# A change to a kernel

A Trainium2 kernel in Tile for eight cores. Each change is traced through the code before it is run; then its result is given, and at the end why.

## The inputs

From the reference program:

~~~python
D_MODEL = 1024
BATCH = 1
SEQ = 256
DEPTH = 2
EPS = 1e-6
MIX_DIM = D_MODEL
CONV_DIM = MIX_DIM // 2
CONV_GROUPS = 8
CONV_K = 3
LSTM_HEADS = 4
LSTM_DIM = MIX_DIM - CONV_DIM
LSTM_DH = LSTM_DIM // LSTM_HEADS
CHUNK = 128
OFF_XIN = 0
OFF_B = OFF_XIN + CONV_DIM
OFF_C = OFF_B + CONV_DIM
OFF_Q = OFF_C + CONV_DIM
OFF_K = OFF_Q + LSTM_DIM
OFF_V = OFF_K + LSTM_DIM
OFF_O = OFF_V + LSTM_DIM
OFF_IF = OFF_O + LSTM_DIM
IN_COLS = OFF_IF + 2 * LSTM_HEADS
N_MEM = 256
X_HEADS = 4
X_DH = D_MODEL // X_HEADS
P_HEADS = 8
N_KEYS = 128
N_EXPERTS = N_KEYS * N_KEYS
P_QDIM = 256
P_HALF = P_QDIM // 2
TOPK = 16
PEER_BLOCK = 128
kernel_name = 'hybrid_conv_mlstm_peer_block'
_drawn_inputs = setup_float32
def setup_float32(seed: int = 0) -> dict:
    key = jax.random.key(0)
    ks = jax.random.split(key, 24)
    def nrm(k, shape, scale):
        return jax.random.normal(k, shape, jnp.float32) * scale
    x = nrm(ks[0], (BATCH, SEQ, D_MODEL), 1.0)
    mem = nrm(ks[1], (BATCH, N_MEM, D_MODEL), 1.0)
    g_mix = 1.0 + nrm(ks[2], (DEPTH, D_MODEL), 0.02)
    w_in = nrm(ks[3], (DEPTH, D_MODEL, IN_COLS), D_MODEL ** -0.5)
    b_i = nrm(ks[4], (DEPTH, LSTM_HEADS), 0.1)
    b_f = 3.0 + nrm(ks[5], (DEPTH, LSTM_HEADS), 0.1)
    b_if = jnp.concatenate([b_i, b_f], axis=-1)
    conv_w = nrm(ks[6], (DEPTH, CONV_K, CONV_DIM), CONV_K ** -0.5)
    conv_b = nrm(ks[7], (DEPTH, CONV_DIM), 0.02)
    g_head = 1.0 + nrm(ks[8], (DEPTH, LSTM_DIM), 0.02)
    w_out = nrm(ks[9], (DEPTH, MIX_DIM, D_MODEL), MIX_DIM ** -0.5)
    g_xattn = 1.0 + nrm(ks[10], (DEPTH, D_MODEL), 0.02)
    g_mem = 1.0 + nrm(ks[11], (DEPTH, D_MODEL), 0.02)
    w_xq = nrm(ks[12], (DEPTH, D_MODEL, D_MODEL), D_MODEL ** -0.5)
    w_xk = nrm(ks[13], (DEPTH, D_MODEL, D_MODEL), D_MODEL ** -0.5)
    w_xv = nrm(ks[14], (DEPTH, D_MODEL, D_MODEL), D_MODEL ** -0.5)
    w_xo = nrm(ks[15], (DEPTH, D_MODEL, D_MODEL), D_MODEL ** -0.5)
    g_ffn = 1.0 + nrm(ks[16], (DEPTH, D_MODEL), 0.02)
    w_pq = nrm(ks[17], (DEPTH, D_MODEL, P_HEADS * P_QDIM), D_MODEL ** -0.5)
    sub_keys = nrm(ks[18], (DEPTH, P_HEADS, 2, N_KEYS, P_HALF), P_HALF ** -0.5)
    u_experts = nrm(ks[19], (DEPTH, N_EXPERTS, D_MODEL), D_MODEL ** -0.5)
    v_experts = nrm(ks[20], (DEPTH, N_EXPERTS, D_MODEL), 0.25)
    g_final = 1.0 + nrm(ks[21], (D_MODEL,), 0.02)
    return {'x': x, 'mem': mem, 'g_mix': g_mix, 'w_in': w_in, 'b_if': b_if, 'conv_w': conv_w,
            'conv_b': conv_b, 'g_head': g_head, 'w_out': w_out, 'g_xattn': g_xattn, 'g_mem': g_mem,
            'w_xq': w_xq, 'w_xk': w_xk, 'w_xv': w_xv, 'w_xo': w_xo, 'g_ffn': g_ffn, 'w_pq': w_pq,
            'sub_keys': sub_keys, 'u_experts': u_experts, 'v_experts': v_experts, 'g_final': g_final}
def setup_float32(seed=0):
    import zlib
    import numpy as np
    out = dict(_drawn_inputs(seed))
    spreads = {}
    factors = {'g_xattn': 7.31, 'g_mem': 5.779, 'g_final': 7.542, 'g_ffn': 3.146}
    for name, (base, spread) in spreads.items():
        noise = np.random.default_rng([zlib.crc32(name.encode()), seed]).standard_normal(out[name].shape)
        drawn = base * np.exp(spread * noise) if base else spread * noise
        out[name] = __import__('jax').numpy.asarray(drawn.astype(out[name].dtype))
    for name, factor in factors.items():
        out[name] = (out[name] * factor).astype(out[name].dtype)
    return out
def setup_inputs():
    return {k: jnp.asarray(v).astype(jnp.bfloat16) for k, v in setup_float32(0).items()}
~~~

## The kernel

This version passes the check below. Parts that the changes do not touch are left out, as marked.

~~~python
import concourse.bass as bass
import concourse.tile as tile
from concourse import mybir
ALL = ("core_a", "core_b", "hbm")
PAIR = ("core_a", "core_b")
BF = mybir.dt.bfloat16
F32 = mybir.dt.float32
HF = mybir.dt.float16
U32 = mybir.dt.uint32
I32 = mybir.dt.int32
OP = mybir.AluOpType
AF = mybir.ActivationFunctionType
AX = mybir.AxisListType
GROUPS = [list(range(8))]
EPS = 1e-6
T = 256
BLOCKS = [(0, 0, 1, 16), (16, 1, 1, 8), (24, 2, 2, 5), (34, 4, 4, 3), (46, 8, 8, 1)]
def input_shard_spec():
    return {
        "x": (None, None, ALL),
        "g_mix": (None, ALL),
        "g_xattn": (None, ALL),
# ... lines 23 to 37 left out
def kernel(tc, ins, outs):
    nc = tc.nc
    out = outs[0]
    V, S, P, PE, SP = nc.vector, nc.scalar, nc.gpsimd, nc.tensor, nc.sync
# ... lines 42 to 51 left out
    ):
        def ps(nm="ps"):
            return pp.tile([128, 512], F32, name=nm, tag="ps")
        def psf(nm="psf"):
            return pfl.tile([128, 512], F32, name=nm, tag="fill")
        def ptilef(nm="trf"):
            return pfl.tile([128, 1024], BF, name=nm, tag="fill")
        fillers = []
        NU = 10
        NV = 7
        def fill(ns):
            while ns > 0 and fillers:
                try:
                    ns -= next(fillers[0])
                except StopIteration:
                    fillers.pop(0)
            if ns > 0:
                warm(ns)
        def finish(gen):
            while gen in fillers:
                fill(100)
        def warm(ns):
            pw = psf("warm")
            for _ in range(max(1, int(ns) // 480)):
                PE.matmul(pw[:], lhsT=ones_bf[:], rhs=wide[:], start=True, stop=True)
        bulk = []
        def load(out, in_, depth=3):
            d = SP.dma_start(out=out, in_=in_)
            if len(bulk) >= 3:
                tc.add_manual_dep(d.ins, bulk[-depth].ins.name, mybir.DependencyInfo(mybir.DependencyClass.Sync, mybir.DependencyReason.DATA), reason="load pacing")
            bulk.append(d)
            return d
        def ptile(nm="tr", dt=BF):
            return pt.tile([128, 1024], dt, name=nm, tag="tr")
# ... lines 86 to 90 left out
        half = bass.ds(par * 128, 128)
        mhalf = bass.ds(128 - par * 128, 256)
        x_sb = cp.tile([128, 2, 128], BF, name="x_sb")
        S.dma_start(out=x_sb[:], in_=ins["x"][0].rearrange("(a p) d -> p a d", p=128))
        gmix = cp.tile([2, 128], BF, name="gmix")
        S.dma_start(out=gmix[:], in_=ins["g_mix"][:, :])
        gvec = cp.tile([32, 128], BF, name="gvec")
        V.memset(gvec[:], 0.0)
        S.dma_start(out=gvec[2:4, :], in_=ins["g_xattn"][:, :])
        S.dma_start(out=gvec[4:6, :], in_=ins["g_ffn"][:, :])
        vecs = cp.tile([64, 128], BF, name="vecs")
        V.memset(vecs[:], 0.0)
        bif_row = cp.tile([1, 2, 2], BF, name="bif_row")
        def load_vecs():
            SP.dma_start(out=bif_row[0:1], in_=ins["b_if"][:, :].rearrange("l (q h) -> l q h", h=4)[:, :, bass.ds(head, 1)].rearrange("l q o -> o l q"))
            SP.dma_start(out=gvec[6:7, :], in_=ins["g_final"][:].rearrange("(a d) -> a d", a=1))
            SP.dma_start(out=vecs[7:9, :], in_=ins["g_head"][:, :])
            SP.dma_start(out=vecs[9:15, 0:64], in_=ins["conv_w"][:, :, :].rearrange("l k c -> (l k) c"))
            SP.dma_start(out=vecs[15:17, 0:64], in_=ins["conv_b"][:, :])
            SP.dma_start(out=vecs[17:33, :], in_=ins["g_mem"][:, :].rearrange("l (k d) -> (l k) d", d=128))
        def load_kxn(pool, nm, src, n, eng, tag=None):
            t = pool.tile([128, 8, n], BF, name=nm, tag=tag or nm)
            step = 8 if n < 256 else 4
            for k in range(0, 8, step):
                load(t[:, k : k + step, :], src[k * 128 : k * 128 + step * 128, :].rearrange("(k p) n -> p k n", p=128))
            return t
        def load_win(l):
            t = wp.tile([128, 8, 712], BF, name=f"win{l}", tag="win")
# ... lines 119 to 130 left out
        def load_wo(l):
            t = wp.tile([128, 4, 128], BF, name=f"wout{l}", tag="wout")
            load(t[:], ins["w_out"][l, 512:1024, :].rearrange("(k p) n -> p k n", p=128))
            return t
        win = [None, None]
        def load_mid(l, stg):
            w = {}
            w["wk"] = load_kxn(stg, f"wk{l}", ins["w_xk"][l], 256, SP)
            w["wv"] = load_kxn(stg, f"wv{l}", ins["w_xv"][l], 256, SP)
            yield w
            w["wq"] = load_kxn(wp, f"wq{l}", ins["w_xq"][l], 256, SP, tag="wq")
            w["wxo"] = load_kxn(wp, f"wxo{l}", ins["w_xo"][l], 128, SP, tag="wxo")
            yield w
            w["wpq"] = load_kxn(stg, f"wpq{l}", ins["w_pq"][l], 256, SP)
            w["keys"] = stg.tile([128, 2, 128], BF, name=f"keys{l}")
            load(w["keys"][:], ins["sub_keys"][l, 0].rearrange("p k c -> k p c"))
            yield w
        LNEXP = "natural_log_exp_and_others"
        S.preload_act_table_set(LNEXP)
        ident = cp.tile([128, 128], BF, name="ident")
        V.memset(ident[:], 0.0)
        P.affine_select(out=ident[:], in_=ident[:], compare_op=OP.not_equal, fill=1.0, base=0, pattern=[[-1, 128]], channel_multiplier=1)
        ident16 = cp.tile([128, 128], HF, name="ident16")
        V.tensor_copy(ident16[:], ident[:])
        identf = cp.tile([128, 128], F32, name="identf")
        V.tensor_copy(identf[:], ident[:])
        onesf = cp.tile([128, 128], F32, name="onesf")
        V.memset(onesf[:], 1.0)
        tri = cp.tile([128, 128], F32, name="tri")
        P.affine_select(out=tri[:], in_=onesf[:], compare_op=OP.is_ge, fill=0.0, base=0, pattern=[[1, 128]], channel_multiplier=-1)
        cmask = cp.tile([128, 384], BF, name="cmask")
# ... lines 162 to 164 left out
        ones_bf = cp.tile([128, 128], BF, name="ones_bf")
        V.memset(ones_bf[:], 1.0)
        wide = cp.tile([128, 512], BF, name="wide")
        V.memset(wide[:], 1.0)
        iota_i = cp.tile([128, 256], I32, name="iota_i")
        P.iota(iota_i[:], pattern=[[1, 256]], base=0, channel_multiplier=0)
        iota_bf = cp.tile([128, 128], HF, name="iota_bf")
        V.tensor_copy(iota_bf[:], iota_i[:, 0:128])
        cols = cp.tile([128, 64], F32, name="cols")
        gcols = cp.tile([128, 8], F32, name="gcols")
# ... lines 175 to 178 left out
        x0 = sp.tile([128, T], F32, name="xT", bufs=2)
        V.tensor_copy(x0[:], trx[:, 0:256])
        V.tensor_copy(gcols[:, 0:2], trx[:, 256:258])
        xT = x0[:]
        bif = cp.tile([128, 2, 2], F32, name="bif")
        taps = cp.tile([64, 6, 64], BF, name="taps")
        def make_cols():
            trv = ptile("trv")
            PE.transpose(trv[:, 0:64], vecs[:], ident[0:64, 0:64])
            PE.transpose(trv[:, 64:96], gvec[:], ident[0:32, 0:32])
            V.tensor_copy(cols[:], trv[:, 0:64])
            V.tensor_copy(gcols[:, 2:7], trv[:, 66:71])
            ps0 = ps("psbif")
            PE.matmul(ps0[:, 0:4], lhsT=ones_bf[0:1, :], rhs=bif_row[:].rearrange("p l q -> p (l q)"), start=True, stop=True)
            V.tensor_copy(bif[:].rearrange("p l q -> p (l q)"), ps0[:, 0:4])
        def make_taps():
            for i in range(6):
                V.tensor_scalar(taps[:, i, :], ident[0:64, 0:64], cols[0:64, 9 + i : 10 + i], None, OP.mult)
        iota8 = cp.tile([128, 128, 8], HF, name="iota8")
        code = cp.tile([128, 54], U32, name="code")
        def make_iotas():
            V.tensor_copy(iota8[:], iota_i[:, 0:128, None].broadcast_to([128, 128, 8]))
            code_i = iota_i[:].rearrange("p (i j) -> p i j", i=16)
            for o, i0, ni, nj in BLOCKS:
                V.tensor_copy(code[:, o : o + ni * nj].rearrange("p (i j) -> p i j", i=ni), code_i[:, i0 : i0 + ni, 0:nj].bitcast(U32))
        turn = [0]
        def broadcast(*items):
            turn[0] += 1
            with tc.collective(replica_groups=GROUPS, shared_outs=[i[0] for i in items], sems=len(items), stream=turn[0] % 4) as cc:
                incs = [cc.remote_dma_broadcast_einops(dst, src, remote_sem=sem, **{kind: pat}) for sem, (dst, src, kind, pat) in zip(cc.sems, items)]
                for sem, inc, item in zip(cc.sems, incs, items):
                    cc.wait_inc(sem, inc, acquire=[item[0]])
        epsc = cp.tile([128, 1], F32, name="epsc")
        V.memset(epsc[:], EPS)
        def rsqrt(dst, src, scale):
            S.activation(dst, src, AF.Ln, bias=epsc[:], scale=scale)
            S.activation(dst, dst, AF.Exp, scale=-0.5)
        def norm_gather(xT, gcol, nm, lo=False):
            xg = sp.tile([128, T], HF, name="xg")
            V.tensor_scalar(xg[:], xT, gcol, None, OP.mult)
            xgT = ap.tile([128, 8, T], HF, name=f"xgT_{nm}", tag="xgT", bufs=2)
            items = [(xgT[:], xg[:], "repeat", "R p f -> S p R f")]
            parts = [xgT]
            if lo:
                xl = sp.tile([128, T], HF, name="xl")
                V.scalar_tensor_tensor(xl[:], xT, gcol, xg[:], OP.mult, OP.subtract)
                xlT = ap.tile([128, 8, T], HF, name=f"xlT_{nm}", tag="xgT", bufs=2)
                items.append((xlT[:], xl[:], "repeat", "R p f -> S p R f"))
                parts.append(xlT)
            item, part = sumsq(xT)
            items.append(item)
            broadcast(*items)
            return parts, part
        def sumsq(xT):
            sq = sp.tile([128, T], HF, name="sq")
            S.activation(sq[:], xT, AF.Square)
            p1 = ps("p1")
            PE.matmul(p1[0:1, 0:T], lhsT=ones_bf[:, 0:1], rhs=sq[:], start=True, stop=True)
            row = sp.tile([1, 2, T], BF, name="ssrow")
            S.copy(row[:, 0], p1[0:1, 0:T])
            V.tensor_tensor(row[:, 1], p1[0:1, 0:T], row[:, 0], OP.subtract)
            part = sp.tile([8, 2, T], BF, name="sspart")
            return (part[:].rearrange("p h t -> p (h t)"), row[:].rearrange("p h t -> p (h t)"), "repeat", "R p f -> S (R p) f"), part
        def rstd_of(part, bc=True, halves=(0, 1), own=False):
            p2 = ps("p2")
            n = len(halves)
            if bc:
                for h in range(2):
                    PE.matmul(p2[:, 0:T], lhsT=ones_bf[0:8, :], rhs=part[:, h, :], start=(h == 0), stop=(h == 1))
            for c, a in enumerate(halves):
                for h in range(2):
                    src = part[:, h, a * 128 : a * 128 + 128] if isinstance(a, int) else part[:, h, a]
                    PE.matmul(p2[:, T + c : T + c + 1], lhsT=src, rhs=ones_bf[0:8, 0:1], start=(h == 0), stop=(h == 1))
            e = T + n
            if own:
                for h in range(2):
                    PE.matmul(p2[:, e : e + 128], lhsT=ones_bf[0:8, :], rhs=part[:, h, half], start=(h == 0), stop=(h == 1))
                e += 128
            rs = sp.tile([128, T + 130], F32, name="rs")
            o = 0 if bc else T
            rsqrt(rs[:, o:e], p2[:, o:e], 1.0 / 1024)
            return (rs[:, 0:T], rs[:, T : T + n]) + ((rs[:, T + n : e],) if own else ())
        def proj(dst, w, lo, n, parts, start=True, stop=True):
            for h, xp in enumerate(parts):
                for k in range(8):
                    PE.matmul(dst, lhsT=w[:, k, lo : lo + n], rhs=xp[:, k, :], start=(start and h == 0 and k == 0), stop=(stop and h == len(parts) - 1 and k == 7))
        def proj_t(dst, w, lo, n, parts, a):
            for h, xp in enumerate(parts):
                for k in range(8):
                    PE.matmul(dst, lhsT=xp[:, k, a * 128 : a * 128 + 128], rhs=w[:, k, lo : lo + n], start=(h == 0 and k == 0), stop=(h == len(parts) - 1 and k == 7))
        rsm = cp.tile([128, 2], F32, name="rsm")
        memT = cp.tile([128, 8, T], BF, name="memT")
        rsmb = cp.tile([128, T], F32, name="rsmb")
        def load_mem(mem_sb):
            for a in range(2):
                load(mem_sb[:, a, :], ins["mem"][0, a * 128 : a * 128 + 128, :])
        scaled = [None, None]
        def scale_mem(l):
            mg = wp.tile([128, 8, T], HF, name=f"mg{l}", tag="gs", bufs=2)
            ml = wp.tile([128, 8, T], HF, name=f"ml{l}", tag="gs", bufs=2)
            scaled[l] = mg, ml
            for k in range(8):
                gm = cols[:, 17 + 8 * l + k : 18 + 8 * l + k]
                S.activation(mg[:, k, :], memT[:, k, :], AF.Copy, scale=gm)
                V.scalar_tensor_tensor(ml[:, k, :], memT[:, k, :], gm, mg[:, k, :], OP.mult, OP.subtract)
                yield 400
        def prep_gen(l, w, dst, stg, mem_sb=None):
            if l == 0:
                ssm = cp.tile([128, 2], F32, name="ssm")
                junk = stg.tile([128, 1024], BF, name="junk", tag="wT", bufs=2)
# ... lines 289 to 292 left out
                rdiag = stg.tile([128, 2, 128], F32, name="rdiag")
# ... lines 294 to 305 left out
            if l == 0:
                yield from scale_mem(0)
            mg, ml = scaled[l]
            kT = wp.tile([128, 2, 2, T], HF, name=f"kT{l}", tag="kT")
            pk = psf("pk")
            kf = stg.tile([128, 2, T], F32, name="kf", tag="wT", bufs=2)
            for b in range(2):
                for h, xp in enumerate([mg, ml]):
                    for k in range(8):
                        PE.matmul(pk[:, b * T : b * T + T], lhsT=w["wk"][:, k, b * 128 : b * 128 + 128], rhs=xp[:, k, :], start=(h == 0 and k == 0), stop=(h == 1 and k == 7))
                    yield 1050
                V.tensor_tensor(kf[:, b], pk[:, b * T : b * T + T], rsmb[:], OP.mult)
                V.tensor_copy(kT[:, 0, b], kf[:, b])
                V.tensor_tensor(kT[:, 1, b], kf[:, b], kT[:, 0, b], OP.subtract)
            dst["k"] = kT
            pv = psf("pv")
            vh = wp.tile([128, 2, 256], HF, name=f"vh{l}", tag="vh")
            for a in range(2):
                proj_t(pv[:, a * 256 : a * 256 + 256], w["wv"], 0, 256, [mg], a)
                yield 1050
                S.activation(vh[:, a, :], pv[:, a * 256 : a * 256 + 256], AF.Copy, scale=rsm[:, a : a + 1])
            dst["v"] = vh
            kyT = stg.tile([128, 2, 128], BF, name="kyT")
            wTs = []
            for p in range(2):
# ... lines 331 to 333 left out
                wT = stg.tile([128, 1024], BF, name="wT", tag="wT", bufs=2)
# ... lines 335 to 344 left out
            wr = wp.tile([128, 8, 256], HF, name=f"wr{l}", tag="wr")
# ... lines 346 to 358 left out
        udone = [0, 0]
        def u_gen(l, uT, vt):
            uns = []
            def load_u(i):
                uns.append(usp.tile([128, 1024], BF, name="un"))
                load(uns[-1][:], ins["u_experts"][l, i * 128 : i * 128 + 128, :], 3 - l)
            for i in range(NU):
                load_u(i)
            def load_v(j):
                load(vt[:, j, :], ins["v_experts"][l, j * 128 : j * 128 + 128, :], 3 - l)
# ... lines 369 to 389 left out
        def mixer(l, xT):
# ... lines 391 to 405 left out
            gt = sp.tile([128, 2, 2], F32, name="gt")
            for a in range(2):
                V.scalar_tensor_tensor(gt[:, :, a], pv[:, bass.ds(a * 256 + 128 + head_v, 2, step=4)], rcol[:, a : a + 1], bif[:, l, :], OP.mult, OP.add)
            nf = sp.tile([128, 2], F32, name="nf")
            V.tensor_scalar(nf[:], gt[:, 1, :], -1.0, 80.0, OP.mult, OP.min)
            lf = sp.tile([128, 2], F32, name="lf")
            S.activation(lf[:], nf[:], AF.Exp)
            S.activation(lf[:], lf[:], AF.Ln, bias=1.0)
            nlf = sp.tile([128, 2], F32, name="nlf")
            V.scalar_tensor_tensor(nlf[:], gt[:, 1, :], -1.0, lf[:], OP.mult, OP.max)
            pqk = ps("pqk")
            own = [xp[:, :, half] for xp in xgT]
            proj(pqk[:, 0:128], w, 192, 128, own)
            proj(pqk[:, 256:512], w, 320, 128, xgT)
            qT = sp.tile([128, 128], HF, name="qT")
            V.scalar_tensor_tensor(qT[:], pqk[:, 0:128], 128.0 ** -0.5, rown, OP.mult, OP.mult)
            kT = sp.tile([128, T], HF, name="kTm")
            V.tensor_tensor(kT[:], pqk[:, 256:512], rstd, OP.mult)
            vv = sp.tile([128, 2, 128], HF, name="vv")
            for a in range(2):
                V.tensor_scalar(vv[:, a, :], pv[:, a * 256 : a * 256 + 128], rcol[:, a : a + 1], None, OP.mult)
            if l == 0:
                make_taps()
            pr = ps("prow")
            prb = pr[0:1, 256:512]
            for a in range(2):
                PE.matmul(pr[0:1, a * 128 : a * 128 + 128], lhsT=gt[:, 0, a : a + 1], rhs=identf[:], start=True, stop=True)
            PE.matmul(pr[0:1, 256:384], lhsT=nlf[:, 0:1], rhs=tri[:], start=True, stop=True)
            PE.matmul(pr[0:1, 384:512], lhsT=nlf[:, 0:1], rhs=onesf[:], start=True, stop=False)
            PE.matmul(pr[0:1, 384:512], lhsT=nlf[:, 1:2], rhs=tri[:], start=False, stop=True)
            nb = sp.tile([1, 256], F32, name="nb")
            S.copy(nb[:], prb)
            crow = sp.tile([1, 256], F32, name="crow")
            V.tensor_tensor(crow[:], pr[0:1, 0:256], nb[:], OP.add)
            mrow = sp.tile([1, 256], F32, name="mrow")
            V.tensor_tensor_scan(mrow[:], crow[:], crow[:], 0.0, OP.max, OP.max)
            erow = nb
            V.tensor_tensor(erow[:], nb[:], mrow[:], OP.subtract)
            nmrow = mrow
            V.tensor_scalar(nmrow[:], mrow[:], -1.0, None, OP.mult)
            V.tensor_scalar(erow[:], erow[:], 42.0, None, OP.min)
            po = ps("po")
            proj(po[:, 0:128], w, 584, 128, own)
            pcv = psf("pcv")
            proj(pcv[:, 0:256], w, 0, 128, xgT)
            pss = ps("pss")
            for a in range(2):
                PE.matmul(pss[:, a * 128 : a * 128 + 128], lhsT=kT[:, a * 128 : a * 128 + 128], rhs=qT[:], start=True, stop=True)
            pd = ps("pd")
            for a in range(2):
                PE.matmul(pd[:, 384 + a : 385 + a], lhsT=crow[:, a * 128 : a * 128 + 128], rhs=onesf[0:1, 0:1], start=True, stop=True)
            ccol = sp.tile([128, 2], F32, name="ccol")
            S.copy(ccol[:], pd[:, 384:386])
            PE.matmul(pd[:, 0:256], lhsT=ident[:], rhs=cmask[:, mhalf], start=True, stop=False)
            PE.matmul(pd[:, 0:256], lhsT=onesf[0:1, :], rhs=nmrow[:, None, half].broadcast_to([1, 2, 128]), start=False, stop=True)
            dw = sp.tile([128, 256], F32, name="dw")
            for a in range(2):
# ... lines 463 to 465 left out
            en = sp.tile([128, 128], F32, name="en")
            S.activation(en[:], pe_[:, 0:128], AF.Exp)
            zo = sp.tile([128, 128], F32, name="zo")
# ... lines 469 to 471 left out
            u1 = sp.tile([64, T], F32, name="u1")
            V.tensor_tensor(u1[:], pcv[0:64, 0:256], rstd[0:64], OP.mult)
            u2 = sp.tile([64, T], F32, name="u2")
            V.tensor_tensor(u2[:], pcv[64:128, 0:256], rstd[64:128], OP.mult)
            u = sp.tile([64, T + 2], HF, name="u")
# ... lines 477 to 480 left out
            sd = sp.tile([128, 256], HF, name="sd")
# ... lines 482 to 492 left out
            bg = sp.tile([64, T], F32, name="bg", tag="u2")
            V.tensor_tensor(bg[:], pcv[0:64, 256:512], rstd[0:64], OP.mult)
            dd = sp.tile([128, 128], F32, name="dd")
# ... lines 496 to 500 left out
            yc = sp.tile([64, T], HF, name="yc")
            V.scalar_tensor_tensor(yc[:], pcc[0:64, 0:256], cols[0:64, 15 + l : 16 + l], bg[:], OP.add, OP.mult)
            hl = sp.tile([128, 128], F32, name="hl", tag="en")
            V.tensor_tensor(hl[:], pn[:, 0:128], dd[:], OP.mult)
            hsq = sp.tile([128, 128], HF, name="hsq")
# ... lines 506 to 509 left out
            hr = sp.tile([128, 128], F32, name="hr", tag="zo")
            rsqrt(hr[:], ph[:, 0:128], 1.0 / 128)
            fill(1000)
            yl = sp.tile([128, 128], HF, name="yl")
            V.scalar_tensor_tensor(yl[:], hl[:], cols[:, 7 + l : 8 + l], hr[:], OP.mult, OP.mult)
            ycT = ap.tile([64, 8, T], HF, name=f"ycT{l}", tag="gat", bufs=2)
            ylT = ap.tile([128, 8, 128], HF, name=f"ylT{l}", tag="gat", bufs=2)
# ... lines 517 to 525 left out
            xn = sp.tile([128, T], F32, name="xT", bufs=2)
            V.tensor_tensor(xn[:], pf[:, 0:256], xT, OP.add)
            return xn[:]
        def xattn(l, xT):
            (xgT, xlT), part = norm_gather(xT, gcols[:, 2 + l : 3 + l], f"xa{l}", lo=True)
            fill(3200)
            wq = mid[l]["wq"]
            pq = ps("xq")
            for b in range(2):
                for h, xp in enumerate((xgT, xlT)):
                    for k in range(8):
                        PE.matmul(pq[:, b * 128 : b * 128 + 128], lhsT=wq[:, k, b * 128 : b * 128 + 128], rhs=xp[:, k, half], start=(h == 0 and k == 0), stop=(h == 1 and k == 7))
            fill(540)
            qh = sp.tile([128, 2, 2, 128], HF, name="qh", tag="qTk")
            S.copy(qh[:, 0].rearrange("p b t -> p (b t)"), pq[:, 0:256])
            V.tensor_tensor(qh[:, 1].rearrange("p b t -> p (b t)"), pq[:, 0:256], qh[:, 0].rearrange("p b t -> p (b t)"), OP.subtract)
            until(prep[l], "k")
            kT = prep[l]["k"]
            pss = ps("xs")
            n = 0
            for hq, hk in [(0, 0), (0, 1), (1, 0)]:
                for b in range(2):
                    PE.matmul(pss[:, 0:256], lhsT=qh[:, hq, b, :], rhs=kT[:, hk, b, :], start=(n == 0), stop=(n == 5))
                    n += 1
            _, rc = rstd_of(part, bc=False, halves=(half,))
            fill(540)
            r16 = sp.tile([128, 1], F32, name="r16")
            V.tensor_scalar(r16[:], rc, 1.0 / 16, None, OP.mult)
            mx = sp.tile([128, 1], F32, name="mx")
            V.reduce_max(mx[:], pss[:, 0:256], axis=AX.X)
            V.scalar_tensor_tensor(mx[:], mx[:], -1.0, r16[:], OP.mult, OP.mult)
            pr = sp.tile([128, 256], F32, name="pr", tag="dw")
            z = sp.tile([128, 1], F32, name="z")
            S.activation(pr[:], pss[:, 0:256], AF.Exp, bias=mx[:], scale=r16[:], accum_out=z[:])
            V.reciprocal(z[:], z[:])
            pb = sp.tile([128, 256], HF, name="pb")
            V.tensor_scalar(pb[:], pr[:], z[:], None, OP.mult)
            fill(900)
            trp = ptile("trp", HF)
            for b in range(2):
                PE.transpose(trp[:, b * 128 : b * 128 + 128], pb[:, b * 128 : b * 128 + 128], ident16[:])
            pT = sp.tile([128, 2, 128], HF, name="pT", tag="yl")
            V.tensor_copy(pT[:], trp[:, 0:256].rearrange("p (b t) -> p b t", b=2))
            until(prep[l], "v")
            vh = prep[l]["v"]
            pov = ps("xo")
            for c in range(2):
                for b in range(2):
                    PE.matmul(pov[:, c * 128 : c * 128 + 128], lhsT=vh[:, b, c * 128 : c * 128 + 128], rhs=pT[:, b, :], start=(b == 0), stop=(b == 1))
            oT = sp.tile([128, 256], HF, name="oT", tag="qT")
            V.tensor_copy(oT[:], pov[:, 0:256])
            oTa = ap.tile([128, 8, 2, 128], HF, name=f"oTa{l}", tag="gat", bufs=2)
            broadcast((oTa[:].rearrange("p r b t -> p r (b t)"), oT[:], "repeat", "R p f -> S p R f"))
            fill(2600)
            wxo = mid[l]["wxo"]
            pf = ps("xf")
            for h in range(4):
                for c in range(2):
                    PE.matmul(pf[:, 0:256], lhsT=wxo[:, 2 * h + c, :], rhs=oTa[:, 2 * h : 2 * h + 2, c, :], start=(h == 0 and c == 0), stop=(h == 3 and c == 1))
            xn = sp.tile([128, T], F32, name="xT", bufs=2)
            V.tensor_tensor(xn[:], pf[:, 0:256], xT, OP.add)
            return xn[:]
        def route(gp, l, a, pk, rcol, sc, sc2, dst):
# ... lines 589 to 591 left out
            sv = gp.tile([128, 2, 16], F32, name="sv", bufs=2)
# ... lines 593 to 601 left out
            cand = gp.tile([128, 54], F32, name="cand", bufs=2)
# ... lines 603 to 605 left out
            si_u = gp.tile([128, 2, 16], U32, name="si_u", bufs=2)
# ... lines 607 to 610 left out
            si = gp.tile([128, 2, 16], HF, name="si", bufs=2)
            V.tensor_copy(si[:], si_u[:])
            yield
            wv = gp.tile([128, 16], F32, name="wv", bufs=2)
            cnd2 = gp.tile([128, 54], F32, name="cnd2", bufs=2)
            V.max(wv[:, 0:8], cand[:])
            yield
            nmx = gp.tile([128, 1], F32, name="nmx", bufs=2)
# ... lines 619 to 624 left out
            ge = gp.tile([128, 16], F32, name="ge", bufs=2)
            gz = gp.tile([128, 1], F32, name="gz", bufs=2)
            S.activation(ge[:], wv[:], AF.Exp, bias=nmx[:], scale=rcol[:, a : a + 1], accum_out=gz[:])
            rk_u = gp.tile([128, 2, 16], U32, name="rk_u", bufs=2)
# ... lines 629 to 632 left out
            rk = gp.tile([128, 2, 16], HF, name="rk", bufs=2)
            V.tensor_copy(rk[:], rk_u[:])
            yield
            e = gp.tile([128, 2, 16, 16], HF, name="eq", bufs=1)
# ... lines 637 to 641 left out
            r48 = gp.tile([128, 3, 16], HF, name="r48", bufs=2)
# ... lines 643 to 649 left out
        def send_routes(gp, r48):
            trr = ptile("trr", HF)
            for q in range(3):
                PE.transpose(trr[0:16, q * 128 : q * 128 + 128], r48[:, q, :], ident16[:])
            rT = gp.tile([16, 3, 128], HF, name="rT", bufs=2)
            V.tensor_copy(rT[:], trr[0:16, 0:384].rearrange("p (q t) -> p q t", q=3))
            prs = gp.tile([128, 3, 16], HF, name="prs", bufs=2)
            broadcast((prs[:], rT[:], "rearrange", "R m q (S t) -> S (R m) q t"))
            return prs
        def one_hots(gp, prs, c):
            at = gp.tile([128, 128, 8], HF, name="at", tag="at", bufs=2)
            bt = gp.tile([128, 128, 8], HF, name="bt", tag="bt", bufs=2)
            q = prs[:, :, None, 8 * c : 8 * c + 8]
            V.tensor_tensor(at[:], iota8[:], q[:, 0].broadcast_to([128, 128, 8]), OP.is_equal)
            V.tensor_tensor(bt[:], iota8[:], q[:, 1].broadcast_to([128, 128, 8]), OP.is_equal)
            V.tensor_tensor(at[:], at[:], q[:, 2].broadcast_to([128, 128, 8]), OP.mult)
            return at, bt
        def gates(gs, ab, c):
            at, bt = ab
            for t4 in range(2):
                pg = ps("pg")
                for tt in range(4):
                    t = 4 * t4 + tt
                    PE.matmul(pg[:, tt * 128 : tt * 128 + 128], lhsT=bt[:, :, t], rhs=at[:, :, t], start=True, stop=True)
                o = 8 * c + 4 * t4
                S.copy(gs[:, :, :, o : o + 4].rearrange("p s i t -> p t (s i)"), pg[:].rearrange("p (t i) -> p t i", t=4))
        def peer(l, xT, gp):
# ... lines 677 to 688 left out
            hT = gp.tile([128, 8, T], HF, name="hT", tag="gr", bufs=2)
            for k in range(0, 8, 2):
                P.tensor_tensor(hT[:, k : k + 2, :], xgT[:, k : k + 2, :], rstd[:, None, :].broadcast_to([128, 2, T]), OP.mult)
            wa = gp.tile([128, 16, T], HF, name="wa")
            RAW = 2
            pas = [None] * 8
            def act_mm(i2):
                while udone[l] < 2 * i2 + 2:
                    fill(100)
                pa = psf("pa")
                src = xgT if i2 < RAW else hT
                for b in range(2):
                    i = 2 * i2 + b
                    for k in range(8):
                        PE.matmul(pa[:, b * T : b * T + T], lhsT=uT[:, k, i * 128 : i * 128 + 128], rhs=src[:, k, :], start=(k == 0), stop=(k == 7))
                pas[i2] = pa[:]
                if i2 < RAW:
                    an = gp.tile([128, 2, T], F32, name="an", tag="at", bufs=2)
                    S.copy(an[:].rearrange("p b t -> p (b t)"), pa[:])
                    P.tensor_tensor(an[:], an[:], rstd[:, None, :].broadcast_to([128, 2, T]), OP.mult)
                    pas[i2] = an[:].rearrange("p b t -> p (b t)")
            def gelu(i2):
                S.activation(wa[:, 2 * i2 : 2 * i2 + 2, :].rearrange("p i t -> p (i t)"), pas[i2], AF.Gelu)
            sc = gp.tile([128, 4, 128], F32, name="sc")
            sc2 = gp.tile([128, 2, 2, 128], F32, name="sc2")
# ... lines 714 to 725 left out
            act_mm(2)
# ... lines 727 to 736 left out
            gss = [wp.tile([128, 8, 16, 16], HF, name="gs", tag="gs", bufs=2) for _ in range(2)]
            grs = [gp.tile([128, 8, 16, 16], HF, name="gr", tag="gr", bufs=2) for _ in range(2)]
            def send_gates(a):
                broadcast((grs[a][:].rearrange("p r i t -> p r (i t)"), gss[a][:].rearrange("p s i t -> p s (i t)"), "rearrange", "R p S f -> S p R f"))
            ab = one_hots(gp, prs0, 0)
            act_mm(5)
            gates(gss[0], ab, 0)
            gelu(4)
            ab = one_hots(gp, prs0, 1)
            act_mm(6)
            gelu(5)
# ... lines 748 to 750 left out
            act_mm(7)
            gelu(6)
            gates(gss[1], ab, 0)
            ab = one_hots(gp, prs1, 1)
            gelu(7)
# ... lines 756 to 768 left out
            for a in range(2):
                od = gp.tile([128, 1024], HF, name="od", tag="at", bufs=2)
                for n in range(2):
                    pf = ps("pvo")
                    for i in range(16):
                        PE.matmul(pf[:], lhsT=wa[:, i, a * 128 : a * 128 + 128], rhs=vt[:, i, n * 512 : n * 512 + 512], start=(i == 0), stop=(i == 15))
                    if n == 0:
                        V.tensor_copy(od[:, 0:512], pf[:])
                    else:
                        S.copy(od[:, 512:1024], pf[:])
                orv = gp.tile([128, 8, 128], HF, name="orv", tag="bt", bufs=2)
                broadcast((orv[:], od[:].rearrange("p (s d) -> p s d", s=8), "rearrange", "R p S f -> S p R f"))
                orvs.append(orv)
            warm(2200)
# ... lines 783 to 786 left out
            xn = sp.tile([128, T], F32, name="xT", bufs=2)
            V.tensor_tensor(xn[:], pz[:, 0:256], xT, OP.add)
            return xn[:]
        def load_woc(l):
            t = wp.tile([64, 8, 128], BF, name=f"woc{l}", tag="woc")
            load(t[:], ins["w_out"][l, 0:512, :].rearrange("(k p) n -> p k n", p=64))
            return t
        def load_out(l):
            return dict(wo=load_wo(l), woc=load_woc(l))
        def until(dst, key):
            while key not in dst:
                fill(100)
        def new_experts(l):
            return ep.tile([128, 8, 2048], BF, name=f"uT{l}", tag="uT"), ep.tile([128, 16, 1024], BF, name=f"vt{l}", tag="vt")
        ENG = {mybir.EngineType.PE, mybir.EngineType.Activation, mybir.EngineType.DVE}
        mid, prep, experts = [None, None], [{}, {}], [None, None]
        for l in range(2):
            with tc.sbuf_pool(name=f"stage{l}", bufs=1, reuse_waits="tile") as stg:
                mem_sb = None
                if l == 0:
                    mem_sb = stg.tile([128, 2, 1024], BF, name="mem_sb")
# ... lines 808 to 835 left out
        xf = sp.tile([128, T], HF, name="xf", tag="ao")
# ... lines 837 to 840 left out
        fo = sp.tile([128, 256], HF, name="fo", tag="yl")
        V.tensor_copy(fo[:], trf[:, 0:256])
        fa = ap.tile([128, 8, 256], HF, name="fa", tag="gat", bufs=2)
        item, part = sumsq(xT)
        broadcast(item, (fa[:], fo[:], "repeat", "R p f -> S p R f"))
        _, rcol = rstd_of(part, bc=False)
        yo = ap.tile([128, 2, 8, 128], BF, name="yo", tag="xgT", bufs=2)
        for a in range(2):
# ... lines 849 to 851 left out
~~~

## The check

Each version is built for the chip and then run in the instruction-level simulator with its race detector on. The run must end, and the outputs must be finite and agree with the reference within bounds. A version can fail by a data race, a semaphore race, a deadlock, NaN or inf, wrong values, a read of memory that it has not written, or a refusal by the build. The simulator fills memory that was never written with NaN and refuses most reads of bytes that still belong to an earlier tile. Tile gives a tile its slot at its first write; tiles of one tag take their slots in the order in which the code first writes them, while other ready work may be reordered; a deadlock over slots is found when the kernel is built.

## Change 1, to the kernel above

~~~diff
--- before.py
+++ after.py
@@ -208,22 +208,30 @@
                 incs = [cc.remote_dma_broadcast_einops(dst, src, remote_sem=sem, **{kind: pat}) for sem, (dst, src, kind, pat) in zip(cc.sems, items)]
                 for sem, inc, item in zip(cc.sems, incs, items):
                     cc.wait_inc(sem, inc, acquire=[item[0]])
+        nonef = cp.tile([1, 1], F32, name="nonef")
+        V.memset(nonef[:], -1.0)
         epsc = cp.tile([128, 1], F32, name="epsc")
         V.memset(epsc[:], EPS)
         def rsqrt(dst, src, scale):
             S.activation(dst, src, AF.Ln, bias=epsc[:], scale=scale)
             S.activation(dst, dst, AF.Exp, scale=-0.5)
-        def norm_gather(xT, gcol, nm, lo=False):
+        def spread(nm, src, own):
+            dst = ap.tile([128, 8, 128 if own else T], HF, name=nm, tag="xgT", bufs=2)
+            if own:
+                src = src.rearrange("p (h t) -> p h t", h=2)[:, None].broadcast_to([128, 4, 2, 128])
+                return dst, (dst[:], src, "rearrange", "R p g h t -> (g h) p R t")
+            return dst, (dst[:], src, "repeat", "R p f -> S p R f")
+        def norm_gather(xT, gcol, nm, lo=False, own=False):
             xg = sp.tile([128, T], HF, name="xg")
             V.tensor_scalar(xg[:], xT, gcol, None, OP.mult)
-            xgT = ap.tile([128, 8, T], HF, name=f"xgT_{nm}", tag="xgT", bufs=2)
-            items = [(xgT[:], xg[:], "repeat", "R p f -> S p R f")]
+            xgT, item = spread(f"xgT_{nm}", xg[:], own)
+            items = [item]
             parts = [xgT]
             if lo:
                 xl = sp.tile([128, T], HF, name="xl")
                 V.scalar_tensor_tensor(xl[:], xT, gcol, xg[:], OP.mult, OP.subtract)
-                xlT = ap.tile([128, 8, T], HF, name=f"xlT_{nm}", tag="xgT", bufs=2)
-                items.append((xlT[:], xl[:], "repeat", "R p f -> S p R f"))
+                xlT, item = spread(f"xlT_{nm}", xl[:], own)
+                items.append(item)
                 parts.append(xlT)
             item, part = sumsq(xT)
             items.append(item)
@@ -242,22 +250,23 @@
         def rstd_of(part, bc=True, halves=(0, 1), own=False):
             p2 = ps("p2")
             n = len(halves)
-            if bc:
-                for h in range(2):
-                    PE.matmul(p2[:, 0:T], lhsT=ones_bf[0:8, :], rhs=part[:, h, :], start=(h == 0), stop=(h == 1))
+            rs = sp.tile([128, T + 130], F32, name="rs")
             for c, a in enumerate(halves):
                 for h in range(2):
                     src = part[:, h, a * 128 : a * 128 + 128] if isinstance(a, int) else part[:, h, a]
-                    PE.matmul(p2[:, T + c : T + c + 1], lhsT=src, rhs=ones_bf[0:8, 0:1], start=(h == 0), stop=(h == 1))
-            e = T + n
+                    PE.matmul(p2[:, c : c + 1], lhsT=src, rhs=ones_bf[0:8, 0:1], start=(h == 0), stop=(h == 1))
+            rsqrt(rs[:, 0:n], p2[:, 0:n], 1.0 / 1024)
+            if not bc:
+                return None, rs[:, 0:n]
+            p3 = ps("p3")
+            for h in range(2):
+                PE.matmul(p3[:, 0:T], lhsT=ones_bf[0:8, :], rhs=part[:, h, :], start=(h == 0), stop=(h == 1))
             if own:
                 for h in range(2):
-                    PE.matmul(p2[:, e : e + 128], lhsT=ones_bf[0:8, :], rhs=part[:, h, half], start=(h == 0), stop=(h == 1))
-                e += 128
-            rs = sp.tile([128, T + 130], F32, name="rs")
-            o = 0 if bc else T
-            rsqrt(rs[:, o:e], p2[:, o:e], 1.0 / 1024)
-            return (rs[:, 0:T], rs[:, T : T + n]) + ((rs[:, T + n : e],) if own else ())
+                    PE.matmul(p3[:, T : T + 128], lhsT=ones_bf[0:8, :], rhs=part[:, h, half], start=(h == 0), stop=(h == 1))
+            e = T + 128 if own else T
+            rsqrt(rs[:, 2 : 2 + e], p3[:, 0:e], 1.0 / 1024)
+            return (rs[:, 2 : 2 + T], rs[:, 0:n]) + ((rs[:, 2 + T : 2 + e],) if own else ())
         def proj(dst, w, lo, n, parts, start=True, stop=True):
             for h, xp in enumerate(parts):
                 for k in range(8):
@@ -307,23 +316,23 @@
                 yield from scale_mem(0)
             mg, ml = scaled[l]
             kT = wp.tile([128, 2, 2, T], HF, name=f"kT{l}", tag="kT")
-            pk = psf("pk")
             kf = stg.tile([128, 2, T], F32, name="kf", tag="wT", bufs=2)
             for b in range(2):
+                pk = psf("pk")
                 for h, xp in enumerate([mg, ml]):
                     for k in range(8):
-                        PE.matmul(pk[:, b * T : b * T + T], lhsT=w["wk"][:, k, b * 128 : b * 128 + 128], rhs=xp[:, k, :], start=(h == 0 and k == 0), stop=(h == 1 and k == 7))
+                        PE.matmul(pk[:, 0:T], lhsT=w["wk"][:, k, b * 128 : b * 128 + 128], rhs=xp[:, k, :], start=(h == 0 and k == 0), stop=(h == 1 and k == 7))
                     yield 1050
-                V.tensor_tensor(kf[:, b], pk[:, b * T : b * T + T], rsmb[:], OP.mult)
+                V.tensor_tensor(kf[:, b], pk[:, 0:T], rsmb[:], OP.mult)
                 V.tensor_copy(kT[:, 0, b], kf[:, b])
                 V.tensor_tensor(kT[:, 1, b], kf[:, b], kT[:, 0, b], OP.subtract)
             dst["k"] = kT
-            pv = psf("pv")
             vh = wp.tile([128, 2, 256], HF, name=f"vh{l}", tag="vh")
             for a in range(2):
-                proj_t(pv[:, a * 256 : a * 256 + 256], w["wv"], 0, 256, [mg], a)
+                pv = psf("pv")
+                proj_t(pv[:, 0:256], w["wv"], 0, 256, [mg], a)
                 yield 1050
-                S.activation(vh[:, a, :], pv[:, a * 256 : a * 256 + 256], AF.Copy, scale=rsm[:, a : a + 1])
+                S.activation(vh[:, a, :], pv[:, 0:256], AF.Copy, scale=rsm[:, a : a + 1])
             dst["v"] = vh
             kyT = stg.tile([128, 2, 128], BF, name="kyT")
             wTs = []
@@ -411,8 +420,10 @@
             lf = sp.tile([128, 2], F32, name="lf")
             S.activation(lf[:], nf[:], AF.Exp)
             S.activation(lf[:], lf[:], AF.Ln, bias=1.0)
-            nlf = sp.tile([128, 2], F32, name="nlf")
-            V.scalar_tensor_tensor(nlf[:], gt[:, 1, :], -1.0, lf[:], OP.mult, OP.max)
+            ni = sp.tile([128, 2], F32, name="ni")
+            V.tensor_scalar(ni[:], gt[:, 0, :], -1.0, None, OP.mult)
+            lsf = sp.tile([128, 2], F32, name="lsf")
+            V.scalar_tensor_tensor(lsf[:], lf[:], -1.0, gt[:, 1, :], OP.mult, OP.min)
             pqk = ps("pqk")
             own = [xp[:, :, half] for xp in xgT]
             proj(pqk[:, 0:128], w, 192, 128, own)
@@ -427,22 +438,22 @@
             if l == 0:
                 make_taps()
             pr = ps("prow")
-            prb = pr[0:1, 256:512]
-            for a in range(2):
-                PE.matmul(pr[0:1, a * 128 : a * 128 + 128], lhsT=gt[:, 0, a : a + 1], rhs=identf[:], start=True, stop=True)
-            PE.matmul(pr[0:1, 256:384], lhsT=nlf[:, 0:1], rhs=tri[:], start=True, stop=True)
-            PE.matmul(pr[0:1, 384:512], lhsT=nlf[:, 0:1], rhs=onesf[:], start=True, stop=False)
-            PE.matmul(pr[0:1, 384:512], lhsT=nlf[:, 1:2], rhs=tri[:], start=False, stop=True)
-            nb = sp.tile([1, 256], F32, name="nb")
-            S.copy(nb[:], prb)
+            for a in range(2):
+                r = pr[0:1, a * 128 : a * 128 + 128]
+                PE.matmul(r, lhsT=ni[:, a : a + 1], rhs=identf[:], start=True, stop=False)
+                if a == 1:
+                    PE.matmul(r, lhsT=lsf[:, 0:1], rhs=onesf[:], start=False, stop=False)
+                PE.matmul(r, lhsT=lsf[:, a : a + 1], rhs=tri[:], start=False, stop=True)
+            prb = ps("prb")
+            PE.matmul(prb[0:1, 0:128], lhsT=lsf[:, 0:1], rhs=tri[:], start=True, stop=True)
+            PE.matmul(prb[0:1, 128:256], lhsT=lsf[:, 0:1], rhs=onesf[:], start=True, stop=False)
+            PE.matmul(prb[0:1, 128:256], lhsT=lsf[:, 1:2], rhs=tri[:], start=False, stop=True)
             crow = sp.tile([1, 256], F32, name="crow")
-            V.tensor_tensor(crow[:], pr[0:1, 0:256], nb[:], OP.add)
-            mrow = sp.tile([1, 256], F32, name="mrow")
-            V.tensor_tensor_scan(mrow[:], crow[:], crow[:], 0.0, OP.max, OP.max)
-            erow = nb
-            V.tensor_tensor(erow[:], nb[:], mrow[:], OP.subtract)
-            nmrow = mrow
-            V.tensor_scalar(nmrow[:], mrow[:], -1.0, None, OP.mult)
+            S.copy(crow[:], pr[0:1, 0:256])
+            nmrow = sp.tile([1, 256], F32, name="mrow")
+            V.tensor_tensor_scan(nmrow[:], pr[0:1, 0:256], pr[0:1, 0:256], 0.0, OP.min, OP.min)
+            erow = sp.tile([1, 256], F32, name="nb")
+            V.tensor_tensor(erow[:], nmrow[:], prb[0:1, 0:256], OP.subtract)
             V.tensor_scalar(erow[:], erow[:], 42.0, None, OP.min)
             po = ps("po")
             proj(po[:, 0:128], w, 584, 128, own)
@@ -451,11 +462,11 @@
             pss = ps("pss")
             for a in range(2):
                 PE.matmul(pss[:, a * 128 : a * 128 + 128], lhsT=kT[:, a * 128 : a * 128 + 128], rhs=qT[:], start=True, stop=True)
+            for a in range(2):
+                PE.matmul(pss[:, 384 + a : 385 + a], lhsT=crow[:, a * 128 : a * 128 + 128], rhs=nonef[:], start=True, stop=True)
+            ccol = sp.tile([128, 2], F32, name="ccol")
+            S.copy(ccol[:], pss[:, 384:386])
             pd = ps("pd")
-            for a in range(2):
-                PE.matmul(pd[:, 384 + a : 385 + a], lhsT=crow[:, a * 128 : a * 128 + 128], rhs=onesf[0:1, 0:1], start=True, stop=True)
-            ccol = sp.tile([128, 2], F32, name="ccol")
-            S.copy(ccol[:], pd[:, 384:386])
             PE.matmul(pd[:, 0:256], lhsT=ident[:], rhs=cmask[:, mhalf], start=True, stop=False)
             PE.matmul(pd[:, 0:256], lhsT=onesf[0:1, :], rhs=nmrow[:, None, half].broadcast_to([1, 2, 128]), start=False, stop=True)
             dw = sp.tile([128, 256], F32, name="dw")
@@ -527,14 +538,14 @@
             V.tensor_tensor(xn[:], pf[:, 0:256], xT, OP.add)
             return xn[:]
         def xattn(l, xT):
-            (xgT, xlT), part = norm_gather(xT, gcols[:, 2 + l : 3 + l], f"xa{l}", lo=True)
+            (xgT, xlT), part = norm_gather(xT, gcols[:, 2 + l : 3 + l], f"xa{l}", lo=True, own=True)
             fill(3200)
             wq = mid[l]["wq"]
             pq = ps("xq")
             for b in range(2):
                 for h, xp in enumerate((xgT, xlT)):
                     for k in range(8):
-                        PE.matmul(pq[:, b * 128 : b * 128 + 128], lhsT=wq[:, k, b * 128 : b * 128 + 128], rhs=xp[:, k, half], start=(h == 0 and k == 0), stop=(h == 1 and k == 7))
+                        PE.matmul(pq[:, b * 128 : b * 128 + 128], lhsT=wq[:, k, b * 128 : b * 128 + 128], rhs=xp[:, k, :], start=(h == 0 and k == 0), stop=(h == 1 and k == 7))
             fill(540)
             qh = sp.tile([128, 2, 2, 128], HF, name="qh", tag="qTk")
             S.copy(qh[:, 0].rearrange("p b t -> p (b t)"), pq[:, 0:256])
@@ -657,8 +668,8 @@
             broadcast((prs[:], rT[:], "rearrange", "R m q (S t) -> S (R m) q t"))
             return prs
         def one_hots(gp, prs, c):
-            at = gp.tile([128, 128, 8], HF, name="at", tag="at", bufs=2)
-            bt = gp.tile([128, 128, 8], HF, name="bt", tag="bt", bufs=2)
+            at = gp.tile([128, 128, 8], HF, name="at", tag="at", bufs=3)
+            bt = gp.tile([128, 128, 8], HF, name="bt", tag="bt", bufs=3)
             q = prs[:, :, None, 8 * c : 8 * c + 8]
             V.tensor_tensor(at[:], iota8[:], q[:, 0].broadcast_to([128, 128, 8]), OP.is_equal)
             V.tensor_tensor(bt[:], iota8[:], q[:, 1].broadcast_to([128, 128, 8]), OP.is_equal)
@@ -703,7 +714,7 @@
                         PE.matmul(pa[:, b * T : b * T + T], lhsT=uT[:, k, i * 128 : i * 128 + 128], rhs=src[:, k, :], start=(k == 0), stop=(k == 7))
                 pas[i2] = pa[:]
                 if i2 < RAW:
-                    an = gp.tile([128, 2, T], F32, name="an", tag="at", bufs=2)
+                    an = gp.tile([128, 2, T], F32, name="an", tag="at", bufs=3)
                     S.copy(an[:].rearrange("p b t -> p (b t)"), pa[:])
                     P.tensor_tensor(an[:], an[:], rstd[:, None, :].broadcast_to([128, 2, T]), OP.mult)
                     pas[i2] = an[:].rearrange("p b t -> p (b t)")
@@ -723,6 +734,8 @@
                     if next(g, 1) == 1:
                         live.remove(g)
             act_mm(1)
+            while udone[l] < 16:
+                fill(100)
             act_mm(2)
             prs0 = send_routes(gp, d0[0])
             for _ in g1:
@@ -740,19 +753,19 @@
                 broadcast((grs[a][:].rearrange("p r i t -> p r (i t)"), gss[a][:].rearrange("p s i t -> p s (i t)"), "rearrange", "R p S f -> S p R f"))
             ab = one_hots(gp, prs0, 0)
             act_mm(5)
+            gelu(4)
             gates(gss[0], ab, 0)
-            gelu(4)
             ab = one_hots(gp, prs0, 1)
+            gelu(5)
             act_mm(6)
-            gelu(5)
             gates(gss[0], ab, 1)
             send_gates(0)
             ab = one_hots(gp, prs1, 0)
+            gelu(6)
             act_mm(7)
-            gelu(6)
             gates(gss[1], ab, 0)
+            gelu(7)
             ab = one_hots(gp, prs1, 1)
-            gelu(7)
             gates(gss[1], ab, 1)
             send_gates(1)
             S.preload_act_table_set(LNEXP)
@@ -767,7 +780,7 @@
                     pass
             orvs = []
             for a in range(2):
-                od = gp.tile([128, 1024], HF, name="od", tag="at", bufs=2)
+                od = gp.tile([128, 1024], HF, name="od", tag="at", bufs=3)
                 for n in range(2):
                     pf = ps("pvo")
                     for i in range(16):
@@ -776,7 +789,7 @@
                         V.tensor_copy(od[:, 0:512], pf[:])
                     else:
                         S.copy(od[:, 512:1024], pf[:])
-                orv = gp.tile([128, 8, 128], HF, name="orv", tag="bt", bufs=2)
+                orv = gp.tile([128, 8, 128], HF, name="orv", tag="bt", bufs=3)
                 broadcast((orv[:], od[:].rearrange("p (s d) -> p s d", s=8), "rearrange", "R p S f -> S p R f"))
                 orvs.append(orv)
             warm(2200)
@@ -842,7 +855,7 @@
         V.tensor_copy(fo[:], trf[:, 0:256])
         fa = ap.tile([128, 8, 256], HF, name="fa", tag="gat", bufs=2)
         item, part = sumsq(xT)
-        broadcast(item, (fa[:], fo[:], "repeat", "R p f -> S p R f"))
+        broadcast((fa[:], fo[:], "repeat", "R p f -> S p R f"), item)
         _, rcol = rstd_of(part, bc=False)
         yo = ap.tile([128, 2, 8, 128], BF, name="yo", tag="xgT", bufs=2)
         for a in range(2):
~~~

### Trace

1. The diff in order.
 a. `nonef` [1,1] F32 = -1 in `cp`.
 b. `spread`: tile of 128 or T columns under tag "xgT"; with `own`, a rearranged broadcast.
 c. `norm_gather` takes `own`.
 d. `rstd_of`: columns in `p2`, wide part in a new bank `p3`; `rs` offsets move.
 e. `prep_gen`: `pk` and `pv` become one bank per trip, tag "fill".
 f. mixer gates: `ni`, `lsf` replace `nlf`.
 g. mixer rows: `pr`, new `prb`, `crow`, `nmrow`, `erow` with signs turned.
 h. `ccol` moves from `pd` to columns 384:386 of `pss`.
 i. xattn uses `own=True` and `xp[:, k, :]`.
 j. tags "at" and "bt" go from 2 to 3 buffers.
 k. peer: loop on `udone[l] < 16`; gelu calls moved.
 l. the final broadcast lists its items in the other order.

2. `nonef` is written by `V.memset(nonef[:], -1.0)` while the kernel is being set up, before any mixer call. Its sole reader is the matmul into `pss`.

3. Shapes in `spread`: `xg` [128,256] becomes [128,2,128], then [128,1,2,128], then [128,4,2,128] with a zero step on g. The pattern "R p g h t -> (g h) p R t" has 4*2 = 8 destinations. Destination 0 is g=0,h=0 and gets tokens 0:128; destination 5 is g=2,h=1 and gets 128:256; destination 7 gets 128:256. Each receives p=128, R=8, t=128, which is the shape of `dst`.

4. Does half h match `par` of the destination? The line defining `par` is left out. xattn's printed output does fix it: `oTa[:, 2 * h : 2 * h + 2, c, :]` is read as 256 consecutive tokens, so rank 2h holds the first half and rank 2h+1 the second. Rank (g h) therefore has parity h, and the delivered tokens equal the old `xp[:, k, half]`. `xp[:, k, :]` is 128 wide, equal to `pq[:, b*128 : b*128+128]`. A source may repeat in a DMA, by the DMA page of the Trainium skill; the destination names each element once. Whether the einops helper takes "(g h)" where other calls write S is not shown; "S (R m) q t" shows grouped axes elsewhere on the right.

5. `rstd_of`, mixer case n=2, own: `rs[:, 0:2]` from `p2[:, 0:2]`; `p3[:, 0:256]` and `p3[:, 256:384]`; e=384, written to `rs[:, 2:386]`. The tile is T+130 = 386 wide, an exact fit. The returned slices are 2:258, 0:2 and 258:386: widths 256, 2, 128. In xattn `halves=(half,)`, bc=False: n=1, `rs[:, 0:1]`. Each accumulation group stops before the next starts in its bank, so a clear of written-bits spoils no open sum.

6. Can `p3` starve? `p2` is released by the two activations of the first `rsqrt`; the Ln reads it and needs nothing from `p3`. No cycle arises from this pair.

7. `prep_gen`: trip b=0 writes `pk[:, 0:T]` in 16 matmuls across two yields, then `kf[:, 0]` reads it; b=1 takes a new tile. The V and S readers come after each group, behind one yield, and need no data of a later "fill" tile, so slots likely come free. `pv` has two trips, each read by one activation. The second trip indexes `vh[:, 1, :]` with `rsm[:, 1:2]`, as before.

8. Signs. Old: nlf = max(-f, lf). New: `lsf` = min(-lf, f) = -nlf. For a=0, `pr` = -i + lsf through `tri`; for a=1, -i + the total of lsf[:,0] through `onesf` + lsf[:,1] through `tri`. With nb the old cumulative nlf, `pr` = -(i + nb) = -crow_old. `prb` = -nb. The scan with min from 0.0 gives -max(0, running max of crow_old) = -mrow_old, the old `nmrow`. `erow` = nmrow - prb = nb - mrow_old, the old value, then clamped at 42 as before. `ccol` = (-crow_old)*(-1) = crow_old.

9. Operand legality of the new Vector reads. `erow` takes `nmrow` from SBUF and `prb` from PSUM: one PSUM input. The scan `V.tensor_tensor_scan(nmrow[:], pr[0:1, 0:256], pr[0:1, 0:256], 0.0, OP.min, OP.min)` takes two tensor inputs from PSUM. The Trainium skill's PSUM page says a VectorE instruction may take at most one; given two, the second reads as zeros and no error is reported. Does that change values? With the second input zero, state = min(min(state, pr), 0). State begins at 0.0, and min never raises it, so the state is already at most 0 and the last min is idle. First element, pr=+2: 0 either way. Middle, pr=-3, state -1: -3 either way. Last, pr=+1, state -5: -5 either way. Both readings give the same row.

10. What remains of that line is a refusal by the build. The page describes the second input's silent zeros and cites no builder check for it; the printed code does not show one either. The replaced code copied one row to SBUF before its add, which fits an author avoiding two PSUM inputs. This stays an open risk, not a shown failure.

11. `S.copy(crow[:], pr...)` and the scan read the same bank from two engines. Could they collide? Semaphores are generated by Tile, which orders any two engines' accesses to one bank of a tensor. The later write of `pss` columns 384:386 follows completed groups on other columns; start clears bits only, and the data of columns 0:256 stay for `sd`. The operands `crow` [1,128] and `nonef` [1,1] share partition 0, both F32.

12. PSUM slots in mixer: `prb` is read by `erow`, which depends on `pr` only, so `pr` and `prb` are both released without any need for `po`, `pcv`, `pss` or `pd`. `pd` becomes shorter-lived. `pss` already lived until `sd` (its reading lines are left out). No new circular hold is seen.

13. Tags "at" and "bt": `one_hots`, `an`, `od` and `orv` all now say 3, so no size disagreement in a printed call. Each slot is 128*8*2 = 2048 bytes; two extra slots are 4 KiB per partition. The total cannot be formed from the printed lines.

14. `while udone[l] < 16: fill(100)`: act_mm(7) already demands 2*7+2 = 16, so the counter reaches 16 by the same generator. Emission moves ahead of `act_mm(2)`; by then `pas[0]` and `pas[1]` live in `an`, so no main-path `pa` bank is held during the drain.

15. gelu order: gelu(4) now precedes gates; `pas[4]` was set before this stretch. gelu(5) follows act_mm(5), gelu(6) follows act_mm(6), gelu(7) follows act_mm(7). Each of these reads of `pa` is written earlier than before. Every `ab` is consumed by its `gates` before it is rebound: (prs0,0), (prs0,1), (prs1,0), (prs1,1) reach the same targets.

16. Final broadcast: `cc.sems`, `incs` and `items` are zipped in one order, so each wait keeps its own destination. `fo` and `row` are both written earlier. `rstd_of(part, bc=False)` returns `rs[:, 0:2]`, two columns for the two halves.

17. Weighing: algebra, indices, slots and waits agree. The riskiest new access is the scan's pair of PSUM inputs; its values are closed by the initial 0.0 with OP.min. A refusal there, or of the "(g h)" pattern, is the main remaining way to fail, followed by space for 4 KiB. The forecast is a pass, with H as the alternative.

Verdict before the run: it passes the check (chance of passing: 66 in 100).

### Result

The version was refused by the build.

~~~text
AssertionError: tensor_tensor_scan: data0 and data1 cannot both be in PSUM
~~~

## Trying a fix

Steps 9 and 10 found it and left the refusal open: `data0` and `data1` of the message are the two `pr[0:1, 0:256]` operands of the `nmrow` scan. Both become `crow[:]`, the SBUF copy of that row. No other printed Vector call reads PSUM twice.

~~~diff
--- before.py
+++ after.py
@@ -452,5 +452,5 @@
             S.copy(crow[:], pr[0:1, 0:256])
             nmrow = sp.tile([1, 256], F32, name="mrow")
-            V.tensor_tensor_scan(nmrow[:], pr[0:1, 0:256], pr[0:1, 0:256], 0.0, OP.min, OP.min)
+            V.tensor_tensor_scan(nmrow[:], crow[:], crow[:], 0.0, OP.min, OP.min)
             erow = sp.tile([1, 256], F32, name="nb")
             V.tensor_tensor(erow[:], nmrow[:], prb[0:1, 0:256], OP.subtract)
~~~

The scan again takes both inputs from SBUF, as before the change. `crow` is F32 like `pr`, is written one line earlier and is never rewritten, so the values stay equal and no tile is added. The bank of `pr` is now released by the copy alone. What remains is a second fault behind the refusal: the grouped pattern in `spread`, 4 KiB more for tags "at" and "bt", or the left-out lines. A pass is likelier than not. Chance of passing: 77 in 100.

The patched version was refused by the build.

~~~text
AssertionError: first group on each side is the rank axis; got ["R"], ["g", "h"]
~~~

### A second try, on top of the first

The scan's refusal is gone; a fault it hid now shows. The message's `["R"]` is the left first group and `["g", "h"]` the right one of `"R p g h t -> (g h) p R t"` in `spread`, added by the change, which step 4 left unproved. Every other printed pattern puts plain `R` and `S` there. Destinations 0 to 7 need halves 0, 1, 0, 1 and so on, so strides over g and h are 0 and 128: no single `S` step gives that from `src`. A repair must lay four copies of the 256 columns out densely, 1024 in all; block S then starts at 128*S, with half S mod 2. The pattern of `orv` fits. Tag "gat" has two 4096-byte slots, likely idle there, since `ycT` and `ylT` feed the mixer's result; `oTa` comes later.

~~~diff
--- before.py
+++ after.py
@@ -219,6 +219,7 @@
             dst = ap.tile([128, 8, 128 if own else T], HF, name=nm, tag="xgT", bufs=2)
             if own:
-                src = src.rearrange("p (h t) -> p h t", h=2)[:, None].broadcast_to([128, 4, 2, 128])
-                return dst, (dst[:], src, "rearrange", "R p g h t -> (g h) p R t")
+                rep = ap.tile([128, 1024], HF, name=f"{nm}_rep", tag="gat", bufs=2)
+                V.tensor_copy(rep[:].rearrange("p (g f) -> p g f", g=4), src[:, None, :].broadcast_to([128, 4, T]))
+                return dst, (dst[:], rep[:].rearrange("p (s d) -> p s d", s=8), "rearrange", "R p S f -> S p R f")
             return dst, (dst[:], src, "repeat", "R p f -> S p R f")
         def norm_gather(xT, gcol, nm, lo=False, own=False):
~~~

Shapes and pattern now match the call for `orv`, and the float16 copies are exact, so each rank receives its own half. The two copies add no space, being 2048 bytes each in existing slots. They wait only for the mixer's last reads, and `oTa` waits for their sends, so no cycle is seen. Risks are left-out uses of "gat", mixing both pattern kinds in one collective, the 4 KiB for "at" and "bt", and later hidden faults. A pass is somewhat likelier. Chance of passing: 69 in 100.

The patched version passed the check.

The run confirms that both refusals are gone and that the outputs agree on the simulator; the patched version was not run on a chip. The patch cures both faults for the check. It gives up the scan's direct PSUM read, though `data0` could have stayed `pr`, and the unmaterialised source. "written one line earlier" is off: the copy stands two lines above the scan. "must lay four copies" holds only if half delivery stays. That "gat" was idle guessed at left-out lines.

## Why change 1 failed

The rule that decides the first refusal: a VectorE instruction may take at most one tensor input from PSUM. It stands in the Trainium skill's PSUM page, and the builder asserts it for this scan. Before the change the scan read `crow` twice, and `crow` was an SBUF tile made by the add of `pr` and `nb`; that tile kept the scan legal.

The second refusal was hidden behind the first. Its rule stands in the builder's message: the first group on each side of a broadcast's pattern is the rank axis. In the kernel before the change `xg` and `xl` went out with "R p f -> S p R f", which obeys it.

On a chip. The build refuses this version, so no program exists and nothing reaches a chip.

The trace in hindsight. The forecast was wrong. Step 9 quoted the faulty line, counted two PSUM inputs and cited the limit of one, then turned to whether values change under zeros. Step 10 then treated refusal as "an open risk, not a shown failure" because no builder check was printed. Together the two steps let that limit count for little. The printed code and that limit were enough to call the line a fault. The page tells of silent zeros and not of a refusal, but with the values shown equal, a refusal was the way left for that fault to fail the check, and step 17 should have weighed it higher.

Step 9's arithmetic, that the last min is idle since the state never exceeds 0, is sound but beside the point. Step 10 read the replaced code's copy before its add as a way to avoid two PSUM inputs; the copy to `nb` does do that for the add, and `crow` did it for the scan. Step 6 says that two activations release `p2`; only the Ln reads it, since the Exp reads and writes `rs`, and nothing in the results turns on this.

Steps 4 and 17 also named the "(g h)" pattern as a possible refusal, and the second run bore that out. Step 3 read "(g h)" as the rank axis, which the builder refuses, so its list of destinations describes no broadcast that this pattern can build. Step 4 saw that grouped axes elsewhere follow a plain S, but the printed code did not state the builder's rule, so that doubt could not be settled by reading. The 4 KiB for the tags "at" and "bt", the third risk, did not stop the patched version.

To carry over. When a change drops an SBUF copy and lets a VectorE instruction read PSUM directly, count its tensor inputs in PSUM, and treat two as a fault, which the build refuses for `tensor_tensor_scan`, even where the values would come out equal. In a broadcast's pattern, keep the rank axis as the plain first group on each side.
